# A change to a kernel

A Trainium2 kernel in Tile for eight cores. Each change is traced through the code before it is run; then its result is given, and at the end why.

## The inputs

From the reference program:

~~~python
D_MODEL = 2048
BATCH = 1
SEQ = 256
DEPTH = 1
GRID_W = 64
NA_HEAD_DIM = 64
NA_WIDTH = D_MODEL // 2
NA_HEADS = NA_WIDTH // NA_HEAD_DIM
NA_WIN_ROWS = 8
NA_WIN_COLS = 16
HG_KEY_DIM = 128
HG_VAL_DIM = 128
HG_WIDTH = D_MODEL // 2
HG_HEADS = HG_WIDTH // HG_VAL_DIM
HG_KEY_WIDTH = HG_HEADS * HG_KEY_DIM
HG_CHUNK = 64
N_BRANCHES = 2
NORM_EPS = 1e-6
IN_COLS = 4 * NA_WIDTH + 3 * HG_KEY_WIDTH + 2 * HG_WIDTH + N_BRANCHES * D_MODEL
kernel_name = "hybrid_natten_hgrn2_gated_merge_encoder"
_drawn_inputs = setup_float32
def setup_float32(seed: int = 0) -> dict:
    key = jax.random.key(0)
    ks = jax.random.split(key, 11)
    f32 = jnp.float32
    nrm = lambda k, s: jax.random.normal(k, s, f32)
    x = nrm(ks[0], (BATCH, SEQ, D_MODEL))
    norm_pre_w = 1.0 + 0.02 * nrm(ks[1], (DEPTH, D_MODEL))
    w_in = nrm(ks[2], (DEPTH, D_MODEL, IN_COLS)) * D_MODEL ** -0.5
    b_gate = 0.02 * nrm(ks[3], (DEPTH, N_BRANCHES * D_MODEL))
    na_rel_bias = 0.1 * nrm(ks[4], (DEPTH, NA_HEADS, 2 * NA_WIN_ROWS - 1, 2 * NA_WIN_COLS - 1))
    hg_lb_logits = 0.5 * nrm(ks[5], (DEPTH + 1, 2, HG_KEY_WIDTH))
    hg_norm_w = 1.0 + 0.02 * nrm(ks[6], (DEPTH, HG_WIDTH))
    w_branch = nrm(ks[7], (DEPTH, NA_WIDTH + HG_WIDTH, D_MODEL)) * NA_WIDTH ** -0.5
    w_out = nrm(ks[8], (DEPTH, D_MODEL, D_MODEL)) * D_MODEL ** -0.5
    norm_post_w = 1.0 + 0.02 * nrm(ks[9], (DEPTH, D_MODEL))
    return {"x": x, "norm_pre_w": norm_pre_w, "w_in": w_in, "b_gate": b_gate,
            "na_rel_bias": na_rel_bias, "hg_lb_logits": hg_lb_logits, "hg_norm_w": hg_norm_w,
            "w_branch": w_branch, "w_out": w_out, "norm_post_w": norm_post_w}
def setup_float32(seed=0):
    import zlib
    import numpy as np
    out = dict(_drawn_inputs(seed))
    spreads = {}
    factors = {'b_gate': 8.0, 'na_rel_bias': 12.269, 'hg_norm_w': 11.446, 'norm_post_w': 11.275}
    for name, (base, spread) in spreads.items():
        noise = np.random.default_rng([zlib.crc32(name.encode()), seed]).standard_normal(out[name].shape)
        drawn = base * np.exp(spread * noise) if base else spread * noise
        out[name] = __import__('jax').numpy.asarray(drawn.astype(out[name].dtype))
    for name, factor in factors.items():
        out[name] = (out[name] * factor).astype(out[name].dtype)
    return out
def setup_inputs():
    return {k: jnp.asarray(v).astype(jnp.bfloat16) for k, v in setup_float32(0).items()}
~~~

## The kernel

This version passes the check below.

~~~python
from contextlib import ExitStack
import concourse.bass as bass
import concourse.tile as tile
from concourse import mybir
BF = mybir.dt.bfloat16
F32 = mybir.dt.float32
I8 = mybir.dt.int8
ACT = mybir.ActivationFunctionType
ALU = mybir.AluOpType
AX = mybir.AxisListType
GROUP = [list(range(8))]
ALL8 = ("core_a", "core_b", "hbm")
T = 256
D = 2048
KC = 16
EPS = 1e-6
CLAMP = -40.0
def input_shard_spec():
    return {
        "na_rel_bias": (None, ALL8, None, None),
        "hg_lb_logits": (None, None, ALL8),
        "hg_norm_w": (None, ALL8),
        "w_branch": (None, None, ALL8),
        "w_out": (None, None, ALL8),
        "norm_post_w": (None, ALL8),
    }
def kernel(tc, ins, outs):
    nc = tc.nc
    V, S, G, PE, SP = nc.vector, nc.scalar, nc.gpsimd, nc.tensor, nc.sync
    x, w_in = ins["x"], ins["w_in"]
    out = outs[0]
    PSUM = bass.MemoryType.PSUM
    with tc.tile_pool(name="sb", bufs=1) as sb, tc.tile_pool(name="wk", bufs=2) as wk, tc.tile_pool(
        name="ps", bufs=2, space=PSUM
    ) as ps, tc.tile_pool(name="pg", bufs=2, space=PSUM) as pgp, ExitStack() as sched:
        ptx = ExitStack()
        ptp = ptx.enter_context(tc.tile_pool(name="pt", bufs=1, space=PSUM))
        pools, turns = [ps], [0]
        def bank(dt=F32):
            p = pools[turns[0] // 2 % len(pools)]
            turns[0] += 1
            return p.tile([128, 512 if dt == F32 else 1024], dt, name="bank", tag="bank")
        def gbank():
            return pgp.tile([128, 512], F32, name="gbank", tag="gbank")
        def lbank():
            return plp.tile([128, 512], F32, name="lbank", tag="lbank")
        sched.enter_context(tc.manual_schedule())
        epst = sb.tile([128, 1], F32, name="epst")
        G.memset(epst[:], EPS)
        one1 = sb.tile([128, 1], F32, name="one1")
        G.memset(one1[:], 1.0)
        def rsqrt(dst, src, scale):
            S.activation(out=dst, in_=src, func=ACT.Ln, scale=scale, bias=epst[:, 0:1])
            S.activation(out=dst, in_=dst, func=ACT.Exp, scale=-0.5)
        zz = sb.tile([128, 512], BF, name="zz")
        V.memset(zz[:], 0.0)
        xs = [[sb.tile([128, 1024], BF, name=f"xs{tt}{h}") for h in range(2)] for tt in range(2)]
        vec = sb.tile([KC, 128], BF, name="vec")
        vec2 = sb.tile([5, 128], BF, name="vec2")
        S.dma_start(out=vec[:], in_=ins["norm_pre_w"][0, :].rearrange("(k p) -> k p", p=128))
        for h in range(2):
            for tt in range(2):
                (SP, S)[h].dma_start(out=xs[tt][h][:], in_=x[0, tt * 128 : (tt + 1) * 128, h * 1024 : (h + 1) * 1024])
        S.preload_act_table_set("natural_log_exp_and_others")
        pid = SP.partition_id()
        vpid = V.partition_id()
        def split(name, n):
            return [sb.tile([128, KC // 2, n], BF, name=f"{name}{h}") for h in range(2)]
        def of(t):
            return lambda k: t[k // 8][:, k % 8, :]
        def load_cols(t, base, parts=(0, 1)):
            n = t[0].shape[2]
            for h in parts:
                SP.dma_start(
                    out=t[h][:],
                    in_=w_in[0, h * 1024 : (h + 1) * 1024, bass.ds(pid * n + base, n)].rearrange("(k p) c -> p k c", p=128),
                )
        def load_full(t, src, order=(0, 1)):
            for h in order:
                SP.dma_start(out=t[h][:], in_=src[0, h * 1024 : (h + 1) * 1024, :].rearrange("(k p) c -> p k c", p=128))
        def hold(*tiles):
            for t in tiles:
                G.memset(t[:, 0, 0:1], 0.0)
        def load_sec(w, base):
            for j in range(4):
                SP.dma_start(
                    out=w[j][:],
                    in_=w_in[0, bass.ds((pid % 2) * 1024, 1024), bass.ds((pid // 2) * 1024 + (base + j * 256), 256)].rearrange("(k p) c -> p k c", p=128),
                )
        (t_hz,) = (split(n, 128) for n in ("w_hz",))
        w_hg = [sb.tile([128, 8, 256], BF, name=f"w_hg{j}") for j in range(4)]
        w_na = [sb.tile([128, 8, 256], BF, name=f"w_na{j}") for j in range(4)]
        t_gb = w_hg[0:2]
        t_wb, t_wo = (split(n, 256) for n in ("wb", "wo"))
        t_ga = [sb.tile([128, n, 256], BF, name=f"w_ga{n}{i}") for i, n in enumerate((4, 4, 8))]
        w_hz, w_gb, wb, wo = (of(t) for t in (t_hz, t_gb, t_wb, t_wo))
        w_ga = lambda k: t_ga[k // 4][:, k % 4, :] if k < 8 else t_ga[2][:, k - 8, :]
        def load_ga(i, k0, n):
            SP.dma_start(out=t_ga[i][:], in_=w_in[0, k0 * 128 : (k0 + n) * 128, bass.ds(pid * 256 + 9216, 256)].rearrange("(k p) c -> p k c", p=128))
        load_ga(0, 0, 4)
        load_ga(1, 4, 4)
        SP.dma_start(out=vec2[0:4, :], in_=ins["hg_lb_logits"][:, :, :].rearrange("l d p -> (l d) p"))
        SP.dma_start(out=vec2[4:5, :], in_=ins["hg_norm_w"][:, :])
        load_sec(w_hg, 4096)
        load_sec(w_na, 0)
        ident = sb.tile([128, 128], BF, name="ident")
        G.memset(ident[:], 1.0)
        G.affine_select(out=ident[:], in_=ident[:], pattern=[[-1, 128]], compare_op=ALU.is_equal, fill=0.0, base=0, channel_multiplier=1)
        scs = sb.tile([128, 8], F32, name="scs")
        G.memset(scs[:], 1.0)
        G.memset(scs[:, 0:2], 0.125)
        scl = sb.tile([128, 1], F32, name="scl")
        V.tensor_copy(scl[:], scs[:, bass.ds(vpid, 1)])
        oEa = [sb.tile([128, 8, 128], BF, name=f"oEa{tt}") for tt in range(2)]
        oEb = [sb.tile([128, 8, 128], BF, name=f"oEb{tt}") for tt in range(2)]
        yE = [[sb.tile([128, 8, 128], BF, name=f"yE{tt}{c}") for c in range(2)] for tt in range(2)]
        zE = [[sb.tile([128, 8, 128], BF, name=f"zE{tt}{n}") for n in range(2)] for tt in range(2)]
        sE = [sb.tile([128, 8, 2], BF, name=f"sE{tt}") for tt in range(2)]
        ra = sb.tile([128, 8, T], BF, name="ra")
        rah = sb.tile([128, 8, T], BF, name="rah")
        bufs = oEa + oEb + yE[0] + yE[1] + zE[0] + zE[1] + sE + [ra, rah]
        cc = sched.enter_context(tc.collective(replica_groups=GROUP, shared_outs=[t[:] for t in bufs], sems=len(bufs)))
        used = []
        def gather(dst, src, **pat):
            sem = cc.sems[len(used)]
            used.append(sem)
            inc = cc.remote_dma_broadcast_einops(dst, src, remote_sem=sem, **(pat or {"repeat": "R p f -> S p R f"}))
            cc.wait_inc(sem, inc, acquire=[dst])
        ones = sb.tile([128, 128], BF, name="ones")
        G.memset(ones[:], 1.0)
        z16 = sb.tile([128, 2, 2, T], BF, name="z16")
        G.memset(z16[:], 0.0)
        lf1 = sb.tile([128, 2, 32], F32, name="lf1")
        lf2 = sb.tile([128, 2, 32], F32, name="lf2")
        G.memset(lf1[:], 0.0)
        G.memset(lf2[:], 0.0)
        qz = sb.tile([128, 2, T], BF, name="qz")
        G.memset(qz[:], 0.0)
        mf = sb.tile([128, 2, 2, 16], I8, name="mf")
        mb = sb.tile([128, 2, 2, 16], I8, name="mb")
        for m_, sgn in ((mf, 1), (mb, -1)):
            G.memset(m_[:], 1)
            for b in range(4):
                blk = m_[32 * b : 32 * b + 32, :, :, :]
                G.affine_select(out=blk, in_=blk, pattern=[[0, 2], [16 * sgn, 2], [sgn, 16]], compare_op=ALU.is_ge, fill=0.0, base=0, channel_multiplier=-sgn)
                if sgn == 1:
                    G.affine_select(out=blk, in_=blk, pattern=[[0, 2], [-16, 2], [0, 16]], compare_op=ALU.is_ge, fill=0.0, base=0, channel_multiplier=1)
                else:
                    G.affine_select(out=blk, in_=blk, pattern=[[0, 2], [16, 2], [0, 16]], compare_op=ALU.is_ge, fill=0.0, base=15, channel_multiplier=-1)
        flip = sb.tile([128, 128], BF, name="flip")
        G.memset(flip[:], 0.0)
        for p0 in (0, 64):
            G.memset(flip[p0 : p0 + 64, p0 : p0 + 64], 1.0)
            G.affine_select(out=flip[p0 : p0 + 64, p0 : p0 + 64], in_=flip[p0 : p0 + 64, p0 : p0 + 64], pattern=[[1, 64]], compare_op=ALU.is_equal, fill=0.0, base=-63, channel_multiplier=1)
        mk = sb.tile([128, 6, 64], BF, name="mk")
        G.memset(mk[:], 0.0)
        for p0 in (0, 64):
            lo, hi = mk[p0 : p0 + 64, :, 0:48], mk[p0 : p0 + 64, :, 16:64]
            G.affine_select(out=lo, in_=lo, pattern=[[0, 6], [1, 48]], compare_op=ALU.is_ge, fill=-1e30, base=-55, channel_multiplier=1)
            G.affine_select(out=hi, in_=hi, pattern=[[0, 6], [-1, 48]], compare_op=ALU.is_ge, fill=-1e30, base=54, channel_multiplier=-1)
        xT = sb.tile([128, KC, T], BF, name="xT")
        ss = sb.tile([128, 2, 4], F32, name="ss")
        rs = sb.tile([128, 2], F32, name="rs")
        vecf = sb.tile([128, KC], F32, name="vecf")
        npwf = vecf
        pwm = bank()
        for _ in range(5):
            PE.matmul(pwm[:], lhsT=zz[:, 0:128], rhs=zz[:], start=True, stop=True)
        V.memset(ss[:], 0.0)
        junk = [sb.tile([128, 1024], BF, name=f"junk{e}") for e in range(2)]
        def sq_s(tt, h, j, c0=0, c1=1024):
            S.activation(out=junk[0][:, c0:c1], in_=xs[tt][h][:, c0:c1], func=ACT.Square, accum_out=ss[:, tt, j : j + 1])
        def sq_v(tt, h, j, c0=0, c1=1024):
            V.scalar_tensor_tensor(out=junk[1][:, c0:c1], in0=xs[tt][h][:, c0:c1], scalar=1.0, in1=xs[tt][h][:, c0:c1], op0=ALU.mult, op1=ALU.mult, accum_out=ss[:, tt, j : j + 1])
        pnw = bank(BF)
        pts = [ptp.tile([128, 4, T], BF, name=f"pt{b}") for b in range(4)]
        def xpose(tt, b):
            for kk in range(4):
                k = b % 2 * 4 + kk
                PE.transpose(pts[b][:, kk, tt * 128 : tt * 128 + 128], xs[tt][b // 2][:, k * 128 : (k + 1) * 128], ident[:])
        def xevac_v(b):
            V.tensor_tensor(out=xT[:, b * 4 : b * 4 + 4, :], in0=pts[b][:], in1=vecf[:, b * 4 : b * 4 + 4].unsqueeze(2).to_broadcast([128, 4, T]), op=ALU.mult)
        def xevac_s(b):
            for kk in range(4):
                k = b * 4 + kk
                S.activation(out=xT[:, k, :], in_=pts[b][:, kk, :], func=ACT.Copy, scale=vecf[:, k : k + 1])
        xTh = sb.tile([128, 8, T], BF, name="xTh")
        def xhalf(b):
            V.tensor_copy(xTh[:, b * 4 : b * 4 + 4, :], xT[:, bass.ds((vpid % 2) * 8 + b * 4, 4), :])
        PE.transpose(pnw[:, 0:KC], vec[:], ident[0:KC, 0:KC])
        V.tensor_copy(vecf[:, 0:KC], pnw[:, 0:KC])
        xpose(0, 0)
        xpose(0, 1)
        for tt, b in ((1, 0), (1, 1), (0, 2), (0, 3), (1, 2), (1, 3)):
            xpose(tt, b)
        dl = sb.tile([128, 2, 2], F32, name="dl")
        sq_s(0, 0, 0)
        sq_v(1, 0, 0, 0, 512)
        sq_s(1, 0, 2, 512, 1024)
        xevac_v(0)
        xevac_s(1)
        xevac_v(2)
        xevac_s(3)
        xhalf(0)
        sq_s(1, 1, 1)
        sq_v(0, 1, 1, 0, 512)
        rrow = sb.tile([128, T], F32, name="rrow")
        def times_rrow(dst, src, n, E=V):
            E.tensor_tensor(out=dst, in0=src, in1=bass.AP(tensor=rrow[:].tensor, offset=rrow[:].offset, ap=[list(rrow[:].ap[0]), [0, n], [1, T]]), op=ALU.mult)
        def rrow_mm():
            pr = bank()
            for tt in range(2):
                for e in range(2):
                    PE.matmul(pr[:, tt * 128 : tt * 128 + 128], lhsT=ones[:], rhs=dg[:, tt, e, :], start=(e == 0), stop=(e == 1))
            S.copy(rrow[:], pr[:, 0:T])
        def projT(dst, w, k0=0, k1=KC):
            for k in range(k0, k1):
                PE.matmul(dst, lhsT=w(k), rhs=xT[:, k, :], start=(k == 0), stop=(k == KC - 1))
        def sec_mm(w, j, rhs, p, ks=None):
            for k, dd in [(k, dd) for k in ks for dd in range(2)] if ks else [(k, dd) for dd in range(2) for k in range(8)]:
                PE.matmul(p[dd], lhsT=w[j][:, k, dd * 128 : dd * 128 + 128], rhs=rhs[:, k, :], start=(k == 0), stop=(k == 7))
        def two(split=False):
            p = bank()
            return [p[:, 0:T], bank()[:, 0:T] if split else p[:, T : 2 * T]]
        ph = sb.tile([128, 8, T], BF, name="ph")
        xTn = sb.tile([128, 8, T], BF, name="xTn")
        gt = sb.tile([128, 2, 2, T], F32, name="gt")
        def gate_mm(pg, c, wg, h):
            for k in range(4 * h, 4 * h + 4):
                PE.matmul(pg[:, 0:T], lhsT=wg(k)[:, c * 128 : c * 128 + 128], rhs=xT[:, k, :], start=(k == 0), stop=(k == KC - 1))
        def gate_pre(b, c, pg):
            V.tensor_tensor(out=gt[:, b, c, :], in0=pg[:, 0:T], in1=rrow[:], op=ALU.mult)
        def gate_tanh(b, c):
            S.activation(out=gt[:, b, c, :], in_=gt[:, b, c, :], func=ACT.Tanh, scale=0.5, bias=bgf[:, 2 * b + c : 2 * b + c + 1])
        pga = [gbank(), gbank()]
        for q in range(2):
            for c in range(2):
                gate_mm(pga[c], c, w_ga, q)
        pnw2 = bank(BF)
        PE.transpose(pnw2[:, 0:5], vec2[:], ident[0:5, 0:5])
        vecg = sb.tile([128, 5], F32, name="vecg")
        V.tensor_copy(vecg[:], pnw2[:, 0:5])
        xhalf(1)
        sq_v(0, 1, 2, 512, 1024)
        V.tensor_reduce(out=rs[:], in_=ss[:], axis=AX.X, op=ALU.add)
        rsqrt(rs[:], rs[:], 1.0 / D)
        dg = sb.tile([128, 2, 2, 128], BF, name="dg")
        S.activation(out=dg[:, 0, 0, :], in_=ident[:], func=ACT.Copy, scale=rs[:, 0:1])
        V.tensor_scalar(out=dg[:, 1, 0, :], in0=ident[:], scalar1=rs[:, 1:2], scalar2=None, op0=ALU.mult)
        for tt in (1, 0):
            V.scalar_tensor_tensor(out=dg[:, tt, 1, :], in0=ident[:], scalar=rs[:, tt : tt + 1], in1=dg[:, tt, 0, :], op0=ALU.mult, op1=ALU.subtract)
        V.tensor_tensor(out=dl[:, 0, :], in0=vecg[:, 2:4], in1=vecg[:, 0:2], op=ALU.subtract)
        V.tensor_tensor(out=dl[:, 1, :], in0=vecg[:, 0:2], in1=vecg[:, 2:4], op=ALU.subtract)
        S.activation(out=dl[:], in_=dl[:], func=ACT.Exp)
        lb2 = sb.tile([128, 2, 2], F32, name="lb2")
        V.tensor_scalar(out=lb2[:], in0=dl[:], scalar1=1.0, scalar2=None, op0=ALU.add)
        V.reciprocal(out=lb2[:], in_=lb2[:])
        lnol = sb.tile([128, 2], F32, name="lnol")
        S.activation(out=lnol[:], in_=lb2[:, 1, :], func=ACT.Ln)
        p0 = two(True)
        sec_mm(w_hg, 0, xTh, p0, range(8))
        ptx.close()
        pools.append(sched.enter_context(tc.tile_pool(name="pm", bufs=2, space=PSUM)))
        turns[0] = 2
        plp = sched.enter_context(tc.tile_pool(name="pl", bufs=2, space=PSUM))
        rrow_mm()
        for j in range(4):
            p = two(j == 3) if j else p0
            if j:
                sec_mm(w_hg, j, xTh, p)
            for dd in range(2):
                times_rrow(ph[:, 2 * j + dd : 2 * j + dd + 1, :], p[dd].unsqueeze(1), 1)
            if j == 0:
                times_rrow(xTn[:, 0:4, :], xTh[:, 0:4, :], 4)
                times_rrow(xTn[:, 4:8, :], xTh[:, 4:8, :], 4, G)
        gather(rah[:], ph[:], rearrange="R p s f -> s p R f")
        hold(t_ga[2])
        load_ga(2, 8, 8)
        NBW = 5 * 31 + 64
        nbx = sb.tile([128, 2, NBW], BF, name="nbx")
        nb = sb.tile([128, 2, 6, 64], BF, name="nb")
        for r in range(2):
            SP.dma_start(
                out=nbx[r * 64 : r * 64 + 64, :, :],
                in_=bass.AP(tensor=ins["na_rel_bias"], offset=(5 - r) * 31 - 48, ap=[[1, 64], [465, 2], [1, NBW]]),
            )
        bg = sb.tile([4, 128], BF, name="bg")
        for b in range(2):
            SP.dma_start(out=bg[2 * b : 2 * b + 2, :], in_=ins["b_gate"][0, bass.ds(pid * 256 + 2048 * b, 256)].rearrange("(c p) -> c p", p=128))
        load_cols(t_hz, 8192)
        load_cols(t_gb, 9216 + 2048, (0,))
        qk = sb.tile([128, 3, T], F32, name="qk")
        ZW = 264
        Z = sb.tile([128, 2, ZW], F32, name="Z")
        V.memset(Z[:, :, 0:1], 0.0)
        zt = Z[:]
        fst = [None, None]
        rahs = rah[:].rearrange("p (s m) t -> p s m t", m=2)
        def forget_a(d):
            fl = wk.tile([128, T], F32, name="fl")
            fst[d] = fl
            V.tensor_tensor(out=fl[:], in0=rahs[:, 1 + d, 0, :], in1=rahs[:, 1 + d, 1, :], op=ALU.add)
            V.tensor_scalar(out=fl[:], in0=fl[:], scalar1=CLAMP, scalar2=None, op0=ALU.max)
        def forget_b():
            es = [[wk.tile([128, T], F32, name=f"e{i}") for i in range(3)] for d in range(2)]
            for d in range(2):
                S.activation(out=es[d][0][:], in_=fst[d][:], func=ACT.Exp, scale=-1.0)
            for d in range(2):
                e, l1, l2 = es[d]
                S.activation(out=l1[:], in_=e[:], func=ACT.Ln, bias=one1[:, 0:1])
                S.activation(out=l2[:], in_=e[:], func=ACT.Ln, scale=lb2[:, 0, d : d + 1], bias=one1[:, 0:1])
                V.tensor_tensor_scan(out=Z[:, d, 1 : 1 + T], data0=l2[:], data1=l1[:], initial=0.0, op0=ALU.add, op1=ALU.subtract)
                G.tensor_tensor(out=fst[d][:], in0=fst[d][:], in1=l1[:], op=ALU.add)
            for d in range(2):
                S.activation(out=qk[:, 2 * d, :], in_=fst[d][:], func=ACT.Exp, scale=-1.0, bias=lnol[:, d : d + 1])
        def zap(off, dims):
            return bass.AP(tensor=zt.tensor, offset=zt.offset + off, ap=[list(zt.ap[0])] + dims)
        def rel(dst, blk, ref):
            n = T // blk
            V.tensor_tensor(
                out=dst.rearrange("p d (n b) -> p d n b", b=blk),
                in0=zap(1, [[ZW - 1, 2], [blk, n], [1, blk]]),
                in1=zap(ref, [[ZW, 2], [blk, n], [0, blk]]),
                op=ALU.subtract)
        lvl, dvs = {}, {}
        def level_a(B):
            level_rel(B)
            level_exp(B)
        def level_rel(B):
            dv = sb.tile([128, 2, T], F32, name=f"dv{B}")
            dvs[B] = dv
            rel(dv[:], 2 * B, B)
        zn = sb.tile([128, 2, 1], F32, name="zn")
        def level_top():
            dv = sb.tile([128, 2, T], F32, name="dv128")
            dvs[128] = dv
            for d in range(2):
                y = 1 - d
                S.activation(out=dv[:, d, 0:128], in_=Z[:, d, y : y + 128], func=ACT.Exp, scale=-1.0, bias=Z[:, d, 128:129])
                S.activation(out=dv[:, d, 128:256], in_=Z[:, d, y + 128 : y + 256], func=ACT.Exp, bias=zn[:, d, :])
        def level_exp(B):
            dvv = dvs[B][:].rearrange("p d (n h b) -> p (d n) h b", h=2, b=B)
            S.activation(out=dvv[:, :, 0, :], in_=dvv[:, :, 0, :], func=ACT.Exp, scale=-1.0)
            S.activation(out=dvv[:, :, 1, :], in_=dvv[:, :, 1, :], func=ACT.Exp, scale=1.0)
        def level_b(B):
            dv5 = dvs[B][:].rearrange("p d (n h b) -> p d n h b", h=2, b=B)
            q5 = qk[:].rearrange("p d (n h b) -> p d n h b", h=2, b=B)
            if B > 16:
                L = sb.tile([128, 2, T], BF, name=f"L{B}")
                L5 = L[:].rearrange("p d (n h b) -> p d n h b", h=2, b=B)
                V.tensor_tensor(out=L5[:, :, :, 0, :], in0=dv5[:, :, :, 0, :], in1=q5[:, 0:2, :, 0, :], op=ALU.mult)
                G.tensor_tensor(out=L5[:, :, :, 1, :], in0=dv5[:, :, :, 1, :], in1=q5[:, 1:3, :, 1, :], op=ALU.mult)
                lvl[B] = L
            else:
                zv = z16[:].rearrange("p d w (n h b) -> p d w n h b", h=2, b=16)
                for d in range(2):
                    V.tensor_tensor(out=zv[:, d, d, :, 0, :], in0=dv5[:, d, :, 0, :], in1=q5[:, d, :, 0, :], op=ALU.mult)
                    G.tensor_tensor(out=zv[:, d, 1 - d, :, 1, :], in0=dv5[:, d, :, 1, :], in1=q5[:, d + 1, :, 1, :], op=ALU.mult)
        def level_mm(B):
            L = lvl[B]
            for n in range(T // (2 * B)):
                lo, mid, hi = n * 2 * B, n * 2 * B + B, (n + 1) * 2 * B
                for d in range(2):
                    s0, s1 = (lo, mid) if d == 0 else (mid, hi)
                    t0, t1 = (mid, hi) if d == 0 else (lo, mid)
                    PE.matmul(ppv[s0 % 128 : s0 % 128 + B, s0 // 128, t0:t1], lhsT=L[:, d, s0:s1], rhs=L[:, d, t0:t1], start=True, stop=True)
        pa = sb.tile([128, 8, T], BF, name="pa")
        def na_mm(j, engines):
            p = two(j == 3)
            sec_mm(w_na, j, xTn, p)
            for dd, e in enumerate(engines):
                if e == "s":
                    S.activation(out=pa[:, 2 * j + dd, :], in_=p[dd], func=ACT.Copy, scale=scl[:, 0:1])
                else:
                    V.tensor_scalar(out=pa[:, 2 * j + dd, :], in0=p[dd], scalar1=scl[:, 0:1], scalar2=None, op0=ALU.mult)
        def turn(dst, r4):
            for kt in range(2):
                for m in range(2):
                    PE.matmul(dst[:, kt * 128 : kt * 128 + 128], lhsT=r4[:, m, kt * 128 : kt * 128 + 128], rhs=ident[:], start=(m == 0), stop=(m == 1))
        na_mm(0, "ss")
        for d in range(2):
            forget_a(d)
        na_mm(1, "vv")
        forget_b()
        na_mm(2, "vs")
        for h in range(2):
            G.tensor_tensor(
                out=nb[:, h, :, :], in0=bass.AP(tensor=nbx[:].tensor, offset=nbx[:].offset + h * NBW, ap=[list(nbx[:].ap[0]), [31, 6], [1, 64]]),
                in1=mk[:], op=ALU.add)
        level_rel(64)
        V.tensor_scalar(out=zn[:], in0=Z[:, :, 128:129], scalar1=-1.0, scalar2=None, op0=ALU.mult)
        V.tensor_tensor(out=qk[:, 1, :], in0=rahs[:, 0, 0, :], in1=rahs[:, 0, 1, :], op=ALU.add)
        na_mm(3, "sv")
        level_top()
        level_rel(32)
        gather(ra[:], pa[:], rearrange="R p s f -> s p R f")
        hold(t_gb[1])
        load_cols(t_gb, 9216 + 2048, (1,))
        load_full(t_wb, ins["w_branch"])
        wpost = sb.tile([128, 256], BF, name="wpost")
        SP.dma_start(out=wpost[:], in_=bass.AP(tensor=ins["norm_post_w"], offset=0, ap=[[0, 128], [1, 256]]))
        load_full(t_wo, ins["w_out"])
        hv = sb.tile([128, 2, 128], BF, name="hv")
        pv = lbank()
        pp = lbank()
        ppv = pp[:].rearrange("p (a t) -> p a t", t=T)
        za = sb.tile([128, T], F32, name="za")
        zb = sb.tile([128, T], F32, name="zb")
        sga = sb.tile([128, T], F32, name="sga")
        sgb = sb.tile([128, T], F32, name="sgb")
        oTb = sb.tile([128, T], BF, name="oTb")
        ras = ra[:].rearrange("p (s m) t -> p s m t", m=2)
        kT = sb.tile([128, T], BF, name="kT")
        def qadd(h):
            hs = slice(h * 64, h * 64 + 64)
            V.tensor_tensor(out=qz[hs, h, :], in0=ras[hs, 0, 0, :], in1=ras[hs, 0, 1, :], op=ALU.add)
        def sigmoid_clamped(dst, z):
            S.activation(out=dst, in_=z, func=ACT.Exp, scale=-1.0)
            S.activation(out=dst, in_=dst, func=ACT.Ln, bias=one1[:, 0:1])
            S.activation(out=dst, in_=dst, func=ACT.Exp, scale=-1.0)
        pz = bank()
        projT(pz[:, 0:T], w_hz, 0, KC)
        bgf = sb.tile([128, 4], F32, name="bgf")
        pbg = bank(BF)
        PE.transpose(pbg[:, 0:4], bg[:], ident[0:4, 0:4])
        turn(pv, rahs[:, 3, :, :])
        gate_mm(pga[0], 0, w_ga, 2)
        level_b(128)
        level_exp(64)
        level_rel(16)
        level_exp(32)
        level_b(64)
        level_exp(16)
        S.copy(hv[:].rearrange("p k d -> p (k d)"), pv[:, 0:T])
        V.tensor_tensor(out=zb[:], in0=pz[:, 0:T], in1=rrow[:], op=ALU.mult)
        V.tensor_scalar(out=zb[:], in0=zb[:], scalar1=CLAMP, scalar2=None, op0=ALU.max)
        sigmoid_clamped(sgb[:], zb[:])
        qadd(0)
        V.tensor_tensor(out=kT[:], in0=ras[:, 1, 0, :], in1=ras[:, 1, 1, :], op=ALU.add)
        qadd(1)
        V.tensor_scalar(out=bgf[:], in0=pbg[:, 0:4], scalar1=0.5, scalar2=None, op0=ALU.mult)
        pw = bank()
        turn(pw, ras[:, 2, :, :])
        av = sb.tile([128, 2, 128], BF, name="av")
        S.copy(av[:], pw[:, 0:T].rearrange("p (k d) -> p k d", k=2))
        sps, mxs, pes, sms = [], [], [], []
        for qt in range(2):
            sp = bank()
            spv = sp[:].rearrange("p (h t) -> p h t", t=T)
            sps.append(spv)
            for h in range(2):
                PE.matmul(spv[:, h, :], lhsT=qz[:, h, qt * 128 : qt * 128 + 128], rhs=kT[:], start=True, stop=False)
                PE.matmul(spv[:, h, :], lhsT=flip[:], rhs=nb[:, h, 2 - 2 * qt : 6 - 2 * qt, :].rearrange("p j c -> p (j c)"), start=False, stop=True)
        dm = sb.tile([128, 2, T], F32, name="dm")
        rel(dm[:], 16, 8)
        V.tensor_scalar(out=dm[:], in0=dm[:], scalar1=-80.0, scalar2=80.0, op0=ALU.max, op1=ALU.min)
        ep = sb.tile([128, 2, T], F32, name="ep")
        en = sb.tile([128, 2, T], F32, name="en")
        S.activation(out=ep[:], in_=dm[:], func=ACT.Exp)
        S.activation(out=en[:], in_=dm[:], func=ACT.Exp, scale=-1.0)
        for qt in range(2):
            spv = sps[qt]
            mx = wk.tile([128, 2], F32, name="mx")
            V.tensor_reduce(out=mx[:], in_=spv, axis=AX.X, op=ALU.max, negate=True)
            mxs.append(mx)
            pe = wk.tile([128, 2, T], BF, name="pe")
            sm = wk.tile([128, 2], F32, name="sm")
            pes.append(pe)
            sms.append(sm)
            for h in range(2):
                S.activation(out=pe[:, h, :], in_=spv[:, h, :], func=ACT.Exp, bias=mx[:, h : h + 1], accum_out=sm[:, h : h + 1])
        G.tensor_tensor(out=za[:], in0=ras[:, 3, 0, :], in1=ras[:, 3, 1, :], op=ALU.add)
        G.tensor_scalar(out=za[:], in0=za[:], scalar1=CLAMP, scalar2=None, op0=ALU.max)
        level_b(32)
        level_b(16)
        lq = sb.tile([128, 2, T], BF, name="lq")
        lk = sb.tile([128, 2, T], BF, name="lk")
        V.tensor_tensor(out=lq[:, 0, :], in0=ep[:, 0, :], in1=qk[:, 1, :], op=ALU.mult)
        G.tensor_tensor(out=lk[:, 1, :], in0=ep[:, 1, :], in1=qk[:, 2, :], op=ALU.mult)
        V.tensor_tensor(out=lk[:, 0, :], in0=en[:, 0, :], in1=qk[:, 0, :], op=ALU.mult)
        G.tensor_tensor(out=lq[:, 1, :], in0=en[:, 1, :], in1=qk[:, 1, :], op=ALU.mult)
        G.tensor_tensor(out=zb[:], in0=zb[:], in1=sgb[:], op=ALU.mult)
        gate_mm(pga[0], 0, w_ga, 3)
        for B in (128, 64):
            level_mm(B)
        for h in (2, 3):
            gate_mm(pga[1], 1, w_ga, h)
        pgb = [bank()]
        gate_mm(pgb[0], 0, w_gb, 0)
        level_mm(32)
        pl = lbank()
        plv = pl[:, 0:128].rearrange("p (v a t) -> p v a t", v=2, a=2)
        for a in range(2):
            for b in range(4):
                c0 = a * 128 + b * 32
                o = slice(b * 32, b * 32 + 32)
                for d in range(2):
                    PE.matmul(ppv[o, a, c0 : c0 + 32], lhsT=z16[:, d, 0, c0 : c0 + 32], rhs=z16[:, d, 1, c0 : c0 + 32], start=(d == 0), stop=(d == 1))
        for a in range(2):
            for b in range(4):
                c0 = a * 128 + b * 32
                o = slice(b * 32, b * 32 + 32)
                for d in range(2):
                    PE.matmul(plv[o, d, a, :], lhsT=lk[:, d, c0 : c0 + 32], rhs=lq[:, d, c0 : c0 + 32], start=True, stop=True)
        gate_mm(pgb[0], 0, w_gb, 1)
        pT = sb.tile([128, 2, T], BF, name="pT")
        for a in range(2):
            S.copy(pT[:, a, :], ppv[:, a, :])
        S.activation(out=sga[:], in_=za[:], func=ACT.Exp, scale=-1.0)
        dqs = [wk.tile([128, 2, 128], BF, name="dq") for qt in range(2)]
        PTs = []
        def over_sum(qt):
            V.reciprocal(out=sms[qt][:], in_=sms[qt][:])
            for h in range(2):
                (V, G)[qt].tensor_scalar(out=dqs[qt][:, h, :], in0=ident[:], scalar1=sms[qt][:, h : h + 1], scalar2=None, op0=ALU.mult)
        pqs = []
        def softmaxT(qt):
            ptb = bank()
            pq_ = ptb[:].rearrange("p (h a t) -> p h a t", h=2, t=128)
            pqs.append(pq_)
            for h in range(2):
                for kt in range(2):
                    PE.matmul(pq_[:, h, kt, :], lhsT=pes[qt][:, h, kt * 128 : kt * 128 + 128], rhs=dqs[qt][:, h, :], start=True, stop=True)
            PTs.append(wk.tile([128, 2, 2, 128], BF, name="PT"))
        def diag(ap, b):
            return bass.AP(tensor=ap.tensor, offset=ap.offset + b * 32, ap=[list(ap.ap[0]), [T + 128, 2], [1, 32]])
        over_sum(0)
        over_sum(1)
        softmaxT(0)
        S.copy(PTs[0][:], pqs[0])
        S.activation(out=sga[:], in_=sga[:], func=ACT.Ln, bias=one1[:, 0:1])
        V.copy_predicated(lf1[:].rearrange("p a t -> p (a t)"), mf[:].rearrange("p a h t -> p (a h t)"), plv[:, 0, :, :].rearrange("p a t -> p (a t)"))
        V.copy_predicated(lf2[:].rearrange("p a t -> p (a t)"), mb[:].rearrange("p a h t -> p (a h t)"), plv[:, 1, :, :].rearrange("p a t -> p (a t)"))
        V.tensor_tensor(out=lf1[:], in0=lf1[:], in1=lf2[:], op=ALU.add)
        for b in range(4):
            o = slice(b * 32, b * 32 + 32)
            V.tensor_tensor(out=diag(pT[o, :, :], b), in0=diag(ppv[o, :, :], b), in1=lf1[o, :, :], op=ALU.add)
        for h in (2, 3):
            gate_mm(pgb[0], 0, w_gb, h)
        po = bank()
        for st in range(2):
            PE.matmul(po[:, 0:T], lhsT=hv[:, st, :], rhs=pT[:, st, :], start=(st == 0), stop=(st == 1))
        osq = sb.tile([128, T], BF, name="osq")
        S.activation(out=osq[:], in_=po[:, 0:T], func=ACT.Square)
        S.activation(out=sga[:], in_=sga[:], func=ACT.Exp, scale=-1.0)
        G.tensor_tensor(out=za[:], in0=za[:], in1=sga[:], op=ALU.mult)
        gate_pre(0, 0, pga[0])
        softmaxT(1)
        oTa = [sb.tile([128, 128], BF, name=f"oTa{tt}") for tt in range(2)]
        def na_mms(tt, poa):
            for h in range(2):
                hs = slice(h * 64, h * 64 + 64)
                for kt in range(2):
                    PE.matmul(poa[hs, :], lhsT=av[:, kt, hs], rhs=PTs[tt][:, h, kt, :], start=(kt == 0), stop=(kt == 1))
        def na_out(tt, poa):
            ts = slice(tt * 128, tt * 128 + 128)
            V.tensor_tensor(out=oTa[tt][:], in0=poa, in1=za[:, ts], op=ALU.mult)
            gather(oEa[tt][:], oTa[tt][:])
        def hg_out(tt):
            ts = slice(tt * 128, tt * 128 + 128)
            V.tensor_tensor(out=oTb[:, ts], in0=ob[:, ts], in1=rb[:, ts], op=ALU.mult)
            gather(oEb[tt][:], oTb[:, ts])
        pn = po[:, 256:512]
        na_mms(0, pl[:, 128:256])
        PE.matmul(pn, lhsT=ones[:], rhs=osq[:], start=True, stop=True)
        rb = sb.tile([128, T], F32, name="rb")
        rsqrt(rb[:], pn, 1.0 / 128)
        S.copy(PTs[1][:], pqs[1])
        S.preload_act_table_set("exp_and_others")
        pgb.append(gbank())
        for h in range(3):
            gate_mm(pgb[1], 1, w_gb, h)
        na_out(0, pl[:, 128:256])
        ob = sb.tile([128, T], F32, name="ob")
        V.scalar_tensor_tensor(out=ob[:], in0=po[:, 0:T], scalar=vecg[:, 4:5], in1=zb[:], op0=ALU.mult, op1=ALU.mult)
        hg_out(0)
        na_mms(1, pl[:, 384:512])
        gate_mm(pgb[1], 1, w_gb, 3)
        na_out(1, pl[:, 384:512])
        hg_out(1)
        gate_pre(0, 1, pga[1])
        G.tensor_scalar(out=wpost[:], in0=wpost[:], scalar1=0.5, scalar2=None, op0=ALU.mult)
        for c in range(2):
            gate_tanh(0, c)
        for c in range(2):
            gate_pre(1, c, pgb[c])
            gate_tanh(1, c)
        S.preload_act_table_set("natural_log_exp_and_others")
        yT = [[sb.tile([128, 128], BF, name=f"yT{tt}{c}") for c in range(2)] for tt in range(2)]
        py = {}
        def y_mm(tt, c, b):
            if (tt, c) not in py:
                py[tt, c] = bank()[:, 0:256].rearrange("p (b t) -> p b t", b=2)
            for r in range(8):
                PE.matmul(py[tt, c][:, b, :], lhsT=wb(b * 8 + r)[:, c * 128 : c * 128 + 128], rhs=(oEa, oEb)[b][tt][:, r, :], start=(r == 0), stop=(r == 7))
        def y_out(tt, c):
            ts = slice(tt * 128, tt * 128 + 128)
            yg = wk.tile([128, 2, 128], F32, name="yg")
            V.scalar_tensor_tensor(out=yg[:], in0=gt[:, :, c, ts], scalar=1.0, in1=py[tt, c], op0=ALU.add, op1=ALU.mult)
            V.tensor_tensor(out=yT[tt][c][:], in0=yg[:, 0, :], in1=yg[:, 1, :], op=ALU.add)
            gather(yE[tt][c][:], yT[tt][c][:])
        for tt in range(2):
            for c in range(2):
                y_mm(tt, c, 0)
            for c in range(2):
                y_mm(tt, c, 1)
                y_out(tt, c)
        px = [[gbank(), gbank()], [lbank(), lbank()]]
        def px_mm(tt):
            for i in range(2):
                n = 256 if tt and i else 512
                PE.matmul(px[tt][i][:, 0:n], lhsT=ident[:], rhs=xs[tt][1][:, i * 512 : i * 512 + n], start=True, stop=False)
            if tt:
                PE.matmul(pxb[:, 0:256], lhsT=ident[:], rhs=xs[tt][1][:, 768:1024], start=True, stop=False)
        px_mm(0)
        def rstd(tt):
            sst = wk.tile([128, 1], F32, name="sst")
            V.tensor_reduce(out=sst[:], in_=sE[tt][:, :, :], axis=AX.XY, op=ALU.add)
            rsqrt(sst[:], sst[:], 0.25 / D)
            return sst
        sst = [None, None]
        for tt in range(2):
            szb = wk.tile([128, 2], BF, name="szb")
            zm = [wk.tile([128, 128], BF, name=f"zm{n}") for n in range(2)]
            for n in range(2):
                pzz = bank()
                for c in range(2):
                    for r in range(8):
                        PE.matmul(pzz[:, 0:128], lhsT=yE[tt][c][:, r, :], rhs=wo(2 * r + c)[:, n * 128 : n * 128 + 128], start=(c == 0 and r == 0), stop=(c == 1 and r == 7))
                junk2 = wk.tile([128, 128], BF, name="junk2")
                if n == 0:
                    V.tensor_tensor(out=zm[n][:], in0=pzz[:, 0:128], in1=wpost[:, n * 128 : n * 128 + 128], op=ALU.mult)
                    gather(zE[tt][0][:], zm[0][:])
                with nc.allow_low_precision(reason="each of the 16 partial sums is rounded once"):
                    S.activation(out=junk2[:], in_=pzz[:, 0:128], func=ACT.Square, accum_out=szb[:, n : n + 1])
                if n == 1:
                    gather(sE[tt][:], szb[:])
                    V.tensor_tensor(out=zm[n][:], in0=pzz[:, 0:128], in1=wpost[:, n * 128 : n * 128 + 128], op=ALU.mult)
                    gather(zE[tt][1][:], zm[1][:])
        pxb = bank()
        px_mm(1)
        pw2 = bank()
        def warm(n):
            b = pw2
            for _ in range(n):
                PE.matmul(b[:], lhsT=zz[:, 0:128], rhs=zz[:], start=True, stop=True)
        warm(6)
        sst[0] = rstd(0)
        def put(tt, v, c0):
            SP.dma_start(out=out[0, tt * 128 : (tt + 1) * 128, c0 : c0 + 512], in_=v)
        for tt in range(2):
            f = sb.tile([128, 8, 256], BF, name=f"f{tt}")
            dz = wk.tile([128, 128], BF, name="dz")
            S.activation(out=dz[:], in_=ident[:], func=ACT.Copy, scale=sst[tt][:, 0:1])
            for n in range(2):
                cs = slice(n * 128, n * 128 + 128)
                V.tensor_scalar(out=f[:, 0:4, cs], in0=zE[tt][n][:, 0:4, :], scalar1=sst[tt][:, 0:1], scalar2=None, op0=ALU.mult)
            for p, r, nr in ((px[tt][0], 4, 2), (px[tt][1], 6, 1), (pxb, 7, 1)) if tt else ((px[tt][0], 4, 2), (px[tt][1], 6, 2)):
                pxv = p[:, 0 : nr * 256].rearrange("p (r n c) -> p r n c", r=nr, n=2)
                for n in range(2):
                    PE.matmul(pxv[:, :, n, :], lhsT=dz[:], rhs=zE[tt][n][:, r : r + nr, :], start=False, stop=(n == 1))
            def fv(i):
                return f[:, 2 * i : 2 * i + 2, :].rearrange("p r c -> p (r c)")
            def addx(E, i):
                E.tensor_tensor(out=fv(i), in0=fv(i), in1=xs[tt][0][:, i * 512 : i * 512 + 512], op=ALU.add)
            if tt == 0:
                addx(V, 0)
                put(tt, fv(0), 0)
                addx(G, 1)
                sst[1] = rstd(1)
                V.tensor_copy(fv(2), px[tt][0][:])
                put(tt, fv(2), 1024)
                put(tt, fv(1), 512)
                late = (fv(3), px[tt][1])
                warm(4)
            else:
                S.copy(late[0], late[1][:])
                put(0, late[0], 1536)
                for i in range(2):
                    addx(V, i)
                    put(tt, fv(i), 512 * i)
                S.copy(fv(2), px[tt][0][:])
                put(tt, fv(2), 1024)
                S.copy(f[:, 6, :], px[tt][1][:, 0:256])
                V.tensor_copy(f[:, 7, :], pxb[:, 0:256])
                put(tt, fv(3), 1536)
~~~

## The check

Each version is built for the chip and then run in the instruction-level simulator with its race detector on. The run must end, and the outputs must be finite and agree with the reference within bounds. A version can fail by a data race, a semaphore race, a deadlock, NaN or inf, wrong values, a read of memory that it has not written, or a refusal by the build. The simulator fills memory that was never written with NaN and refuses most reads of bytes that still belong to an earlier tile. Tile gives a tile its slot at its first write; tiles of one tag take their slots in the order in which the code first writes them, while other ready work may be reordered; a deadlock over slots is found when the kernel is built.

## Change 1, to the kernel above

~~~diff
--- before.py
+++ after.py
@@ -81,16 +81,16 @@
         def hold(*tiles):
             for t in tiles:
                 G.memset(t[:, 0, 0:1], 0.0)
-        def load_sec(w, base):
-            for j in range(4):
-                SP.dma_start(
-                    out=w[j][:],
-                    in_=w_in[0, bass.ds((pid % 2) * 1024, 1024), bass.ds((pid // 2) * 1024 + (base + j * 256), 256)].rearrange("(k p) c -> p k c", p=128),
-                )
+        def load_sec(dst, col, k0=0, n=8):
+            SP.dma_start(
+                out=dst[:],
+                in_=w_in[0, bass.ds((pid % 2) * 1024 + k0 * 128, n * 128), bass.ds((pid // 2) * 1024 + col, 256)].rearrange("(k p) c -> p k c", p=128),
+            )
         (t_hz,) = (split(n, 128) for n in ("w_hz",))
-        w_hg = [sb.tile([128, 8, 256], BF, name=f"w_hg{j}") for j in range(4)]
+        w_hg = [None] + [sb.tile([128, 8, 256], BF, name=f"w_hg{j}") for j in range(1, 4)]
+        w_h3 = [sb.tile([128, 4, 256], BF, name=f"w_h3{i}") for i in range(2)]
         w_na = [sb.tile([128, 8, 256], BF, name=f"w_na{j}") for j in range(4)]
-        t_gb = w_hg[0:2]
+        t_gb = w_hg[1:3]
         t_wb, t_wo = (split(n, 256) for n in ("wb", "wo"))
         t_ga = [sb.tile([128, n, 256], BF, name=f"w_ga{n}{i}") for i, n in enumerate((4, 4, 8))]
         w_hz, w_gb, wb, wo = (of(t) for t in (t_hz, t_gb, t_wb, t_wo))
@@ -101,8 +101,12 @@
         load_ga(1, 4, 4)
         SP.dma_start(out=vec2[0:4, :], in_=ins["hg_lb_logits"][:, :, :].rearrange("l d p -> (l d) p"))
         SP.dma_start(out=vec2[4:5, :], in_=ins["hg_norm_w"][:, :])
-        load_sec(w_hg, 4096)
-        load_sec(w_na, 0)
+        for i in range(2):
+            load_sec(w_h3[i], 4096, 4 * i, 4)
+        for j in range(1, 4):
+            load_sec(w_hg[j], 4096 + j * 256)
+        for j in range(3):
+            load_sec(w_na[j], j * 256)
         ident = sb.tile([128, 128], BF, name="ident")
         G.memset(ident[:], 1.0)
         G.affine_select(out=ident[:], in_=ident[:], pattern=[[-1, 128]], compare_op=ALU.is_equal, fill=0.0, base=0, channel_multiplier=1)
@@ -216,9 +220,10 @@
         def projT(dst, w, k0=0, k1=KC):
             for k in range(k0, k1):
                 PE.matmul(dst, lhsT=w(k), rhs=xT[:, k, :], start=(k == 0), stop=(k == KC - 1))
-        def sec_mm(w, j, rhs, p, ks=None):
-            for k, dd in [(k, dd) for k in ks for dd in range(2)] if ks else [(k, dd) for dd in range(2) for k in range(8)]:
-                PE.matmul(p[dd], lhsT=w[j][:, k, dd * 128 : dd * 128 + 128], rhs=rhs[:, k, :], start=(k == 0), stop=(k == 7))
+        def sec_mm(w, rhs, p, dds=(0, 1)):
+            for dd in dds:
+                for k in range(8):
+                    PE.matmul(p[dd], lhsT=w[:, k, dd * 128 : dd * 128 + 128], rhs=rhs[:, k, :], start=(k == 0), stop=(k == 7))
         def two(split=False):
             p = bank()
             return [p[:, 0:T], bank()[:, 0:T] if split else p[:, T : 2 * T]]
@@ -258,23 +263,31 @@
         lnol = sb.tile([128, 2], F32, name="lnol")
         S.activation(out=lnol[:], in_=lb2[:, 1, :], func=ACT.Ln)
         p0 = two(True)
-        sec_mm(w_hg, 0, xTh, p0, range(8))
+        for k in range(8):
+            for dd in range(2):
+                PE.matmul(p0[dd], lhsT=w_h3[k // 4][:, k % 4, dd * 128 : dd * 128 + 128], rhs=xTh[:, k, :], start=(k == 0), stop=(k == 7))
         ptx.close()
         pools.append(sched.enter_context(tc.tile_pool(name="pm", bufs=2, space=PSUM)))
         turns[0] = 2
         plp = sched.enter_context(tc.tile_pool(name="pl", bufs=2, space=PSUM))
-        rrow_mm()
-        for j in range(4):
-            p = two(j == 3) if j else p0
-            if j:
-                sec_mm(w_hg, j, xTh, p)
+        def evac_h(j, p):
             for dd in range(2):
                 times_rrow(ph[:, 2 * j + dd : 2 * j + dd + 1, :], p[dd].unsqueeze(1), 1)
-            if j == 0:
-                times_rrow(xTn[:, 0:4, :], xTh[:, 0:4, :], 4)
-                times_rrow(xTn[:, 4:8, :], xTh[:, 4:8, :], 4, G)
+        p1 = two(True)
+        sec_mm(w_hg[1], xTh, p1, (0,))
+        rrow_mm()
+        evac_h(0, p0)
+        sec_mm(w_hg[1], xTh, p1, (1,))
+        times_rrow(xTn[:, 0:4, :], xTh[:, 0:4, :], 4)
+        times_rrow(xTn[:, 4:8, :], xTh[:, 4:8, :], 4, G)
+        evac_h(1, p1)
+        for j in (2, 3):
+            p = two(True)
+            sec_mm(w_hg[j], xTh, p)
+            evac_h(j, p)
         gather(rah[:], ph[:], rearrange="R p s f -> s p R f")
-        hold(t_ga[2])
+        hold(w_na[3])
+        load_sec(w_na[3], 768)
         load_ga(2, 8, 8)
         NBW = 5 * 31 + 64
         nbx = sb.tile([128, 2, NBW], BF, name="nbx")
@@ -367,7 +380,7 @@
         pa = sb.tile([128, 8, T], BF, name="pa")
         def na_mm(j, engines):
             p = two(j == 3)
-            sec_mm(w_na, j, xTn, p)
+            sec_mm(w_na[j], xTn, p)
             for dd, e in enumerate(engines):
                 if e == "s":
                     S.activation(out=pa[:, 2 * j + dd, :], in_=p[dd], func=ACT.Copy, scale=scl[:, 0:1])
@@ -541,8 +554,8 @@
         for st in range(2):
             PE.matmul(po[:, 0:T], lhsT=hv[:, st, :], rhs=pT[:, st, :], start=(st == 0), stop=(st == 1))
         osq = sb.tile([128, T], BF, name="osq")
+        S.activation(out=sga[:], in_=sga[:], func=ACT.Exp, scale=-1.0)
         S.activation(out=osq[:], in_=po[:, 0:T], func=ACT.Square)
-        S.activation(out=sga[:], in_=sga[:], func=ACT.Exp, scale=-1.0)
         G.tensor_tensor(out=za[:], in0=za[:], in1=sga[:], op=ALU.mult)
         gate_pre(0, 0, pga[0])
         softmaxT(1)
~~~

### Trace

1. The hunks in order.
 - `load_sec` becomes one DMA per call, with `k0` and `n`. `w_hg[0]` becomes `None`; two tiles `w_h3` of [128,4,256] are added; `t_gb` moves to `w_hg[1:3]`.
 - Loads: two half loads into `w_h3`, three into `w_hg[1..3]`, three into `w_na[0..2]`.
 - `sec_mm` takes the weight tile itself, plus `dds`.
 - The first projection is written inline over `w_h3`. `p1 = two(True)` and half of its matmuls now stand before `rrow_mm()`, and the evacuation moves to `evac_h`. This touches PSUM tag `bank` in `ps` and `pm`, and the counter `turns`.
 - `hold(w_na[3])` and its load replace `hold(t_ga[2])`, after the gather of `rah`.
 - `na_mm` passes `w_na[j]`.
 - The `sga` Exp and the `osq` Square swap places on ScalarE.

2. SBUF space. `w_hg[0]` was 8·256·2 = 4096 bytes per partition. The two `w_h3` tiles are 4·256·2 = 2048 bytes each, together 4096. The total does not move.

3. Addresses of the half loads. `(pid % 2) * 1024 + k0 * 128` with `k0 = 4`, `n = 4` gives rows 512 to 1023 of the core's half, or 1536 to 2047 on odd cores, inside 2048. Columns start at `(pid // 2) * 1024 + 4096`, the same as the old `j = 0`. The rearranged source is [128,4,256], which matches `dst`. In the matmul, k = 0..3 reads `w_h3[0][:, k]` and k = 4..7 reads `w_h3[1][:, k-4]`; k = 7 reads index 3. Rows and weights pair with `xTh[:, k, :]` as before.

4. Does any reader still name `w_hg[0]`? `sec_mm` is called with `w_hg[1]` and, for j in (2, 3), `w_hg[j]`; `t_gb` is `w_hg[1:3]`. Nobody indexes entry 0, so `None` is never used.

5. Reuse of `w_hg[1]` and `w_hg[2]` as `t_gb`. `load_cols(t_gb, 9216 + 2048, (0,))` comes after the projections that read `w_hg[1]`, and the second half follows `hold(t_gb[1])`. Both are tile accesses whose WAR dependences are tracked, and the shape [128,8,256] is unchanged, so `t[0].shape[2]` is 256.

6. PSUM slots around `rrow_mm`. At `p0 = two(True)` the list is still `pools = [ps]`, so both calls of `bank()` draw from `ps`, whose `bufs=2`. The `ps` tiles so far are `pwm`, `pnw`, `pnw2`, p0[0], p0[1]. The inline loop writes p0[0] and p0[1] at k = 0, so the two p0 tiles hold both `ps` slots once the earlier ones are released.

 Then `pm` is appended and `turns[0] = 2`. The index is `turns[0] // 2 % len(pools)`:
 - turn 2: 1 % 2 = 1, `pm`, p1[0];
 - turn 3: 1 % 2 = 1, `pm`, p1[1];
 - turn 4: 2 % 2 = 0, `ps`, the tile `pr` in `rrow_mm`.
 
 Earlier, `rrow_mm` ran straight after the reset, so `pr` took turn 2 and a fresh `pm` slot. The inserted `p1` pushes it onto `ps`.

7. Can `pr` get a `ps` slot? Its first write is the matmul with `lhsT=ones[:]`, and it needs p0[0] or p0[1] released. A release depends on all accessors of the tile. The readers of p0 are in `evac_h(0, p0)`: `times_rrow(ph[...], p[dd].unsqueeze(1), 1)`, for dd = 0 and 1. Each of those reads `rrow` as `in1`. `rrow` is written only by `S.copy(rrow[:], pr[:, 0:T])`, which reads `pr`.

 So the chain is: `pr` waits for release of a p0 tile; that release waits for `evac_h(0, p0)`; that waits for `rrow`; `rrow` waits for `pr`. The chain closes on itself.

8. Could another slot break the chain? `pools` is [ps, pm] only; `lbank` and `gbank` belong to other pools and tags. The four `pt` banks freed by `ptx.close()` went to `pm` and `pl`, not to `ps`. Could the slot be counted free because `pr` is written before `evac_h` in the code? The release covers every accessor of the tile, later ones included, and overwriting p0 there would lose its sums anyway. Could reordering help? The chain is made of data and slot dependences, so no order of the instructions satisfies it. It is the same on every core.

9. Remaining places. The later turns would be 5, 6 for j = 2 and 7, 8 for j = 3; j = 2 then takes one `ps` and one `pm` slot, each emptied by an `evac_h` that needs only a finished `rrow`. No second cycle shows there.

10. `hold(w_na[3])` is the tile's first write; the following `load_sec(w_na[3], 768)` overwrites it, and column 768 equals the old j = 3 base. `na_mm(3, "sv")` reads it afterwards. `load_ga(2, 8, 8)` follows on the SP queue without its own memset; its tile has no earlier user, and `gate_mm(pga[0], 0, w_ga, 2)` reads it later with a tracked dependence.

11. The ScalarE swap. `sga` Exp reads `sga` after its Ln, and `osq` Square reads `po`; they share no bytes. The multiply on GpSimd still follows the Exp, and `pn` still follows `osq`.

12. Weighing. Loads, shapes, space and the swap close. The slot cycle of steps 6 and 7 is certain on every schedule and is met while slots are assigned, before any value exists. The forecast is a deadlock found when the kernel is built, at the bank of `rrow_mm`.

Verdict before the run: it deadlocks (chance of passing: 3 in 100).

### Result

The version deadlocked.

~~~text
concourse.bass_interp.DeadlockException: Deadlock detected!
Tile bank_389 (needed by I-390, InstMatmult from kernel.py::218) is waiting for a slot of tag 'bank' (without tag= or offset=, a tile's tag is its name) of pool 'ps' (bufs=2); all of that tag's slots are held by bank_354, bank_355.
If the tiles on a line above must be live at the same time, raise bufs= for their tag or give some of them another tag.
Core 0, ins I-391, InstMatmult from kernel.py::218 deadlocked waiting for instruction I-390, InstMatmult from kernel.py::218 to start in instruction I-391
Core 0, ins I-392, InstMatmult from kernel.py::218 deadlocked waiting for instruction I-391, InstMatmult from kernel.py::218 to start in instruction I-392
Core 0, ins I-394, InstTensorCopy from kernel.py::219 deadlocked waiting for instruction I-391, InstMatmult from kernel.py::218 to complete in instruction I-394
Core 0, ins I-394, InstTensorCopy from kernel.py::219 deadlocked waiting for instruction I-393, InstMatmult from kernel.py::218 to complete in instruction I-394
Core 0, ins I-395, InstTensorTensor from kernel.py::213 deadlocked waiting for instruction I-394, InstTensorCopy from kernel.py::219 to complete in instruction I-395
Core 0, ins I-396, InstTensorTensor from kernel.py::213 deadlocked waiting for instruction I-394, InstTensorCopy from kernel.py::219 to complete in instruction I-396
Core 0, ins I-396, InstTensorTensor from kernel.py::213 deadlocked waiting for instruction I-395, InstTensorTensor from kernel.py::213 to start in instruction I-396
Core 0, ins I-397, InstMatmult from kernel.py::226 deadlocked waiting for instruction I-393, InstMatmult from /
~~~

## Trying a fix

Steps 6 and 7 found it: `bank_389`, needed by I-390 at line 218, is `pr`; `bank_354` and `bank_355` are the p0 pair in 'ps'. A repair must give `pr` a free bank: `lbank` is unused there, and `p1` keeps both its banks.

~~~diff
--- before.py
+++ after.py
@@ -213,5 +213,5 @@
             E.tensor_tensor(out=dst, in0=src, in1=bass.AP(tensor=rrow[:].tensor, offset=rrow[:].offset, ap=[list(rrow[:].ap[0]), [0, n], [1, T]]), op=ALU.mult)
         def rrow_mm():
-            pr = bank()
+            pr = lbank()
             for tt in range(2):
                 for e in range(2):
~~~

`plp` is open and empty at `rrow_mm()`, so `pr` waits for no p0 reader; `pv` takes the second slot and `pp` follows the copy to `rrow`. The new risk is the turn count: `na_mm(0)` now starts at turn 8 instead of 7. Recounting puts `pgb[0]` with `ptb` in 'pm' and `po` with the second `ptb` in 'ps', each released by work issued before the next user. PSUM stays at eight banks. Chance of passing: 90 in 100.

The patched version passed the check.

The run confirms that the slot cycle is gone and that no second fault follows it in the check; the patched version was not run on a chip. The patch cures the fault: `pr` draws from `pl`, which no `p0` reader has to free. It keeps both `p1` banks and the early projection. It gives up one free `pl` slot until the copy to `rrow` has ended, so one later `lbank` tile waits for that. The code shows another place to mend as well: with `p1 = two()` the pair would share one bank at turn 2, and `pr` would take turn 3, the second slot of `pm`. It would give up one of the two `p1` banks.

## Why change 1 failed

A tile needs a free slot of its own tag in its own pool, and a slot comes free only after every access of its holder, those later in the code included. The rule is in Tile's release of slots; the pool follows from the code's round-robin over `pools`. Before the change, `rrow_mm()` directly followed `turns[0] = 2`, so `pr` took a fresh bank of `pm` while the `p0` pair kept `ps`.

On a chip. The build stops while the instructions are being ordered, so no program exists and nothing reaches a chip.

The trace in hindsight. The forecast was right. Steps 6 and 7 decided it, and they hold. The space total of step 2 and the turns of step 9 hold on a recount. The message confirms the pool, its two slots and their two holders. It does not settle steps 3, 5, 10 and 11, since the build stopped before any value was computed; the patched version keeps those lines and passed the check, though no run tested one of them alone. With the patch `pr` no longer takes a turn, so the later turns of step 9 each come one earlier: 4 and 5 for j = 2, both `ps`, and 6 and 7 for j = 3, both `pm`.

To carry over. When a bank is taken before another in code that rotates through pools by a counter, recount which pool each later bank gets, and check that no bank waits for a slot whose holders are freed only by that bank's own result.
